# A change to a kernel

A Trainium2 kernel in raw Bass. Each change is traced through the code before it is run; then its result is given, and at the end why.

## The inputs

From the reference program:

~~~python
D_MODEL = 1024
BATCH = 1
SEQ = 256
DEPTH = 2
N_MEM = 256
XA_HEADS = 4
XA_HD = D_MODEL // XA_HEADS
W_A = D_MODEL
H_A = 8
HD_A = W_A // H_A
CONV_A = 4
C_RG = 8.0
W_B = D_MODEL // 2
POOL_WINDOWS = (2, 4, 8, 16)
G_B = len(POOL_WINDOWS)
HD_B = W_B // G_B
IN_AB = 2 * W_A + W_B
OUT_AB = W_A + W_B
CONV_C = 31
D_FF = 3 * D_MODEL
CONV_F = 3
EPS = 1e-6
N_EVEN = (DEPTH + 1) // 2
N_ODD = DEPTH // 2
DEPTH_2 = 1
HEAD_DIM = 64
BLOCK = 128
DIL_PATTERNS = ((128, 1), (512, 4), (2048, 16))
N_DIL_GROUPS = 3
DIL_HEADS_PER_GROUP = 8
DIL_HEADS = N_DIL_GROUPS * DIL_HEADS_PER_GROUP
DIL_WIDTH = DIL_HEADS * HEAD_DIM
DIL_MERGED = DIL_HEADS_PER_GROUP * HEAD_DIM
SWA_WINDOW = 128
SWA_Q_HEADS = 16
SWA_KV_HEADS = 2
SWA_Q_WIDTH = SWA_Q_HEADS * HEAD_DIM
SWA_KV_WIDTH = SWA_KV_HEADS * HEAD_DIM
IN_WIDTHS = (DIL_WIDTH, DIL_WIDTH, DIL_WIDTH, SWA_Q_WIDTH, SWA_KV_WIDTH, SWA_KV_WIDTH, D_MODEL, D_MODEL)
IN_WIDTH = sum(IN_WIDTHS)
MOE_GROUPS = 4
EXPERTS_PER_GROUP = 8
def setup_inputs(seed=0):
    out = dict(first_inputs(seed))
    for name, value in second_inputs(seed + 1).items():
        if name != "x":
            out[name + "_2"] = value
    return out
def setup_inputs(seed=0):
    import zlib
    import numpy as np
    out = dict(_drawn_inputs(seed))
    spreads = {}
    factors = {'a_gate_x_b': 8.0,
     'a_gate_a_b': 8.0,
     'c_norm': 8.501,
     'c_b_pw1': 14.597,
     'c_ln_b': 7.907,
     'c_b_pw2': 2.7,
     'xa_norm': 8.0,
     'xa_mem_norm': 6.512,
     'f_dw_b': 8.106,
     'b_group_2': 8.0,
     'b_router_2': 2.939,
     'c_dw_b': 8.0,
     'c_ln_g': 3.129}
    for name, (base, spread) in spreads.items():
        noise = np.random.default_rng([zlib.crc32(name.encode()), seed]).standard_normal(out[name].shape)
        drawn = base * np.exp(spread * noise) if base else spread * noise
        out[name] = __import__('jax').numpy.asarray(drawn.astype(out[name].dtype))
    for name, factor in factors.items():
        out[name] = (out[name] * factor).astype(out[name].dtype)
    return out
~~~

## The kernel

This version passes the check below. Parts that the changes do not touch are left out, as marked.

~~~python
from contextlib import ExitStack, contextmanager
import numpy as np
import concourse.bass as bass
from concourse import mybir
F32 = mybir.dt.float32
F32R = mybir.dt.float32r
ACT = mybir.ActivationFunctionType
ALU = mybir.AluOpType
AX = mybir.AxisListType
P = 128
T = 256
TT = T // P
D = 1024
KC = D // P
SLAB = 1024
# ... lines 16 to 21 left out
CAP = 64
PAIRS_E = NE // 2
EXPERT = 12
CONV_A, CONV_C, CONV_F = 4, 31, 3
# ... lines 26 to 31 stand in the diff
SLOPES_SWA = [2.0 ** (-8.0 * (h + 1) / 16) for h in range(16)]
PHASES = [("abin", 20), ("k0", 8), ("gates", 4), ("v0", 8), ("about", 12), ("q0", 8), ("wo0", 8),
          ("f0", 3 * FJ), ("pw1", 16), ("k1", 8), ("v1", 8), ("pw2", 8), ("q1", 8), ("wo1", 8),
          ("f1", 3 * FJ), ("win", 62), ("brd", 4), ("brs", 8), ("wout", 8), ("moe", EXPERT * NE)]
S0, _n = {}, 0
for _name, _k in PHASES:
    S0[_name] = _n
# ... lines 39 to 46 left out
C0, _n = {}, 0
for _name, _k in COLS:
# ... lines 49 to 51 left out
USES, USE0 = [], {}
def _uses(name, who):
    USE0[name] = len(USES)
    USES.extend(who)
def _attn_uses(n):
    out = []
    for h in range(n + 1):
        if h < n:
            out += ["a", "a"]
# ... lines 61 to 77 stand in the diff
_uses("v0", "v" * 4)
_uses("q0", "v" * 8)
_uses("x0", _attn_uses(XH))
_uses("f0", "vv" * FJ)
_uses("pw1", "v" * 16)
_uses("k1", "v" * 8)
_uses("v1", "v" * 4)
# ... lines 85 to 98 stand in the diff
    ["ab", "mem", "xa0", "f0", "c", "lnmean", "ln", "xa1", "f1", "final", "mix", "moe", "out"])}
PAIRS = {n: i for i, n in enumerate(["abin", "q0", "f0", "pw1", "q1", "f1", "win", "moe"])}
ACCS = {n: i for i, n in enumerate(["about", "wo0", "f0", "pw2", "wo1", "f1", "brd", "brs", "wout", "moe"])}
KB = 1024
MAP = [("raw", 48), ("wh", 16), ("wl", 16), ("x", 8), ("ah", 8), ("al", 8), ("mh", 8), ("ml", 8),
       ("yh", 12), ("yl", 12), ("arena", 46), ("konst", 6.5), ("cols", 3.25), ("tmp", 7), ("memr", 1)]
OFF, _o = {}, 0
for _name, _k in MAP:
    OFF[_name] = _o
    _o += int(_k * KB)
def glu_slab(base, J, kind, j):
    if kind == "d":
# ... lines 111 to 116 stand in the diff
    def __add__(self, k):
        return At(self.base + k, self.step, self.i)
    def of(self, f):
        a = f(self.base)
        if self.i is None:
            return a
        return self.i * (f(self.base + self.step) - a) + a
# ... lines 124 to 126 left out
    def done(self, ins, sem=None):
        sem = self.chain if sem is None else sem
        if self.last is not None:
            self.before = (self.last, self.count[self.last.name])
        ins.then_inc(sem, 1)
        base, k = self.count.get(sem.name, (None, 0))
        self.count[sem.name] = (base, k + 1)
        self.last = sem
# ... lines 135 to 141 left out
        before = {s.name: self.count.get(s.name, (None, 0))[1] for s in raised}
# ... lines 143 to 152 left out
def program(nc, stream, cols_in, konst_in, masks_in, x_in, mem_in, router_in, out):
    ctx = ExitStack()
    with ctx:
        first_free = (nc.sbuf_base + 63) // 64 * 64
        def sb(name, where, at_kb, shape, dt=F32):
            return nc.alloc_sbuf_tensor_at(name, shape, dt, offset=first_free + OFF[where] + int(at_kb * KB))
        sems = {}
        def S(name):
            if name not in sems:
                sems[name] = ctx.enter_context(nc.semaphore(name))
            return sems[name]
        raw = sb("raw", "raw", 0, [P, RAW, SLAB])
        wh = sb("wh", "wh", 0, [P, SPLIT, SLAB], F32R)
        wl = sb("wl", "wl", 0, [P, SPLIT, SLAB], F32R)
        x = sb("x_res", "x", 0, [P, KC, T])
        ah = sb("ah", "ah", 0, [P, KC, T], F32R)
        al = sb("al", "al", 0, [P, KC, T], F32R)
        mh = sb("mh", "mh", 0, [P, KC, T], F32R)
        ml = sb("ml", "ml", 0, [P, KC, T], F32R)
        yh = sb("yh", "yh", 0, [P, 12, T], F32R)
        yl = sb("yl", "yl", 0, [P, 12, T], F32R)
# ... lines 174 to 190 left out
        cf = sb("cf", "arena", 27, [P, 2, T])
        uf = sb("uf", "arena", 29, [P, 2, T])
        hid = sb("hid", "arena", 31, [P, 2, T])
        q2 = sb("q2", "arena", 0, [P, 20, T])
# ... lines 195 to 202 stand in the diff
        onehot = sb("onehot", "arena", 16, [P, 2, TT, 4 * CAP], F32R)
        silu = sb("silu", "arena", 20, [P, DE])
        hide = sb("hidden_e", "arena", 22, [P, DE])
        ht_hi = sb("hidden_turned_hi", "arena", 24, [P, DE // P, 3 * CAP], F32R)
# ... lines 207 to 231 left out
        rstd_b = sb("rstd_b", "tmp", 5.5, [P, T])
# ... lines 233 to 239 left out
        pw = [ctx.enter_context(nc.psum_tensor(f"pw{n}", [P, 512], F32)) for n in range(4)]
        acc = [ctx.enter_context(nc.psum_tensor(f"acc{n}", [P, 512], F32)) for n in range(4)]
        def acc_of(n):
            return acc[n // 2][:, (n % 2) * T:(n % 2) * T + T]
# ... lines 244 to 247 left out
        raw_in = [S(f"raw_in{n}") for n in range(RAW)]
        w_hi, w_lo_v, w_lo_p = S("w_hi"), S("w_lo_vector"), S("w_lo_pool")
        slab_done, mm_done = S("slab_done"), S("products_done")
        empty_v, empty_a = S("bank_emptied_vector"), S("bank_emptied_scalar")
        acc_full, acc_out = S("sum_full"), S("sum_taken")
        sq_ready, stat_full, ms_ready = S("squares"), S("sums_full"), S("mean_square")
        rstd_ready, diag_ready, bc_full = S("rstd_column"), S("diagonal"), S("spread_full")
        rstd_b_ready = S("rstd_spread")
        pair_hi, pair_lo = S("a_hi"), S("a_lo")
        block = ctx.enter_context(nc.Block())
        def wait_split(eng, s):
            if s.base % 2 == 0:
                eng.wait_ge(w_lo_v, s.of(lambda n: n // 2 + 1))
            else:
                eng.wait_ge(w_lo_p, s.of(lambda n: (n + 1) // 2))
        def wait_slab(eng, s):
            eng.wait_ge(slab_done, s.of(lambda n: n + 1))
        def wait_emptied(eng, u):
            eng.wait_ge(empty_v if USES[u] == "v" else empty_a, emptied(u))
        def wait_acc(eng, phase, n):
            n |= 1
            if n < KC - 1:
                eng.wait_ge(acc_full, (KC - 1) * ACCS[phase] + n + 1)
            else:
                wait_slab(eng, At(S0[phase] + dict(PHASES)[phase] - 1))
        def wait_new_x(eng, phase, c):
            eng.wait_ge(acc_out, KC * ACCS[phase] + c + 1)
# ... lines 275 to 290 left out
        def glu_steps(J):
            trips = (J - 6) // 4
            return trips, 4 + 4 * trips
        @block.sync
        def _(sp):
# ... lines 296 to 312 stand in the diff
            def outputs_at(p):
                return [S0["moe"] + EXPERT * (2 * p + e) + 8 + k for e in range(2) for k in range(4)]
            for n, d in enumerate(inputs_at(0)):
                load(At(S0["moe"] + n), At(d))
            with sp.Fori(0, PAIRS_E - 1) as i:
# ... lines 318 to 321 left out
            sp.wait_ge(S("overflow_known"), 1)
            over = sp.value_load(overflow[0:1, 0:1], min_val=0, max_val=1)
            with sp.If(over > 0):
                for s in range(NSLAB - 2, NSLAB):
                    wait_split(sp, At(s))
                with sp.Fori(0, NE) as i:
                    sp.wait_ge(S("dense_down"), i + 1)
# ... lines 329 to 331 left out
            sp.wait_ge(S("x_final"), KC)
            sp.dma_start(out, x[:]).then_inc(S("out_done"), 16)
            sp.wait_ge(S("out_done"), 16)
        @block.scalar
        def _(act):
            A = Program(act, S("scalar_chain"))
# ... lines 338 to 347 stand in the diff
                    A.done(act.activation(sq[:, c, :], src[:, c, :], ACT.Square), sq_ready)
                    if gain is not None:
                        A.done(act.activation(ah[:, c, :], src[:, c, :], ACT.Copy, scale=col(gain, c)), pair_hi)
# ... lines 351 to 372 left out
            for n in range(20):
# ... lines 374 to 376 left out
                if 10 <= n < 18:
                    wait_emptied(act, USE0["abin"] + n - 10)
# ... lines 379 to 387 left out
            for n in range(4):
                split(At(S0["gates"] + n + AHEAD))
                for h in (2 * n, 2 * n + 1):
# ... lines 391 to 396 left out
                    A.done(act.activation(t[2 + h % 2][:], pw[u % 4][:, T:2 * T], ACT.Tanh, bias=hba[:, h:h + 1],
                                          scale=0.5), empty_a)
                    A.fence()
                    A.done(act.activation(a_t[:, h, :], t[2 + h % 2][:], ACT.Exp, bias=n4sp[:, h:h + 1],
                                          scale=n4sp[:, h:h + 1]))
                    A.done(act.activation(z[:, 8 + h, :], t[2 + h % 2][:], ACT.Tanh, bias=p4sp[:, h:h + 1],
                                          scale=p4sp[:, h:h + 1]), S("gates_through"))
                wait_emptied(act, USE0["gates"] + 3 * n + 2)
# ... lines 405 to 412 left out
            def row_splits(phase):
                for n in range(dict(PHASES)[phase]):
                    split(At(S0[phase] + n + AHEAD))
            def cross(l):
                name, n_u = f"x{l}", USE0[f"x{l}"]
                for h in range(XH + 1):
# ... lines 419 to 424 left out
                    if h >= 1:
                        for qt in range(TT):
                            k = x_turn(h - 1) + qt
                            act.wait_ge(mm_done, MM0[name] + k + 1)
# ... lines 429 to 432 left out
                        act.wait_ge(mm_done, MM0[name] + k + 1)
# ... lines 434 to 436 left out
            def glu(name, J):
                base = S0[name]
                def step(j, i=None):
                    def slab(kind):
# ... lines 441 to 444 left out
                    act.wait_ge(S(name + "_conv"), (jj + 1).of(lambda n: n))
# ... lines 446 to 448 left out
                    act.wait_ge(S(name + "_hidden"), (jj + 1).of(lambda n: n))
                    A.done(act.activation(yh[:, j % 4, :], hid[:, j % 2, :], ACT.Copy), S(name + "_hid_hi"))
                trips, rest = glu_steps(J)
# ... lines 452 to 470 left out
            def glu_tanh(c):
                wait_emptied(act, USE0["pw1"] + 2 * c + 1)
# ... lines 473 to 484 left out
            for c in range(KC):
                act.wait_ge(S("ln_scaled"), c + 1)
                A.done(act.activation(cv[:, c, :], cv[:, c, :], ACT.Silu, bias=col("c_ln_b", c),
                                      scale=col("c_ln_g", c)), S("ln_silu"))
                A.fence()
                A.done(act.activation(yh[:, c, :], cv[:, c, :], ACT.Copy), S("ln_hi"))
            row_splits("pw2")
            squares(x, lambda c: wait_new_x(act, "pw2", c), "xa_norm1")
            row_splits("q1")
            cross(1)
            row_splits("wo1")
            squares(x, lambda c: wait_new_x(act, "wo1", c), "f_norm1")
# ... lines 497 to 508 stand in the diff
                        at, n = (0, P) if qt == 0 else (3 * P, 2 * P)
                        act.wait_ge(S("attn2_max"), 2 * m + qt + 1)
                        s_ap = sc[:, m % 2, at:at + n * groups(kind)]
                        A.fence()
                        if kind == "s":
                            A.done(act.activation(esink[:, qt:qt + 1], col("sinks", h), ACT.Exp,
# ... lines 515 to 535 stand in the diff
            row_splits("wout")
            squares(x, lambda c: wait_new_x(act, "wout", c))
            for j in range(4):
                act.wait_ge(S("h_turned"), j + 1)
                A.done(act.activation(htok_hi[:, j // 2, 512 * (j % 2):512 * (j % 2) + 512], pw[j][:, :], ACT.Copy),
# ... lines 541 to 548 left out
            def gather_hi(j):
                act.wait_ge(S("gathered"), (j + 1).of(lambda n: n))
# ... lines 551 to 559 left out
            def turned_hi(p):
                act.wait_ge(S("hidden_turned"), (p + 1).of(lambda n: n))
                A.done(act.activation(both_of_pairs(ht_hi[:]), pw[2][:, :].rearrange("p (n e s) -> p n e s", n=4, e=2),
                                      ACT.Copy), S("hidden_turned_hi"))
            def back_out(p):
                act.wait_ge(S("slots_turned"), (p + 1).of(lambda n: n))
                A.done(act.activation(back[:, p.base % 2, :], pw[3][:, 0:T], ACT.Copy), S("slots_turned_out"))
            def period(p, i):
                pp = per_trip(p, i)
                for n in range(24 if p else 16):
# ... lines 570 to 579 left out
                    if n == 15:
                        wait_slab(act, s)
                        if p:
                            act.wait_ge(S("hidden_done"), pp.of(lambda n: n))
# ... lines 584 to 609 left out
            squares(x, lambda c: wait_new_x(act, "moe", c))
        @block.gpsimd
        def _(pool):
            G = Program(pool, S("pool_chain"))
            def split(s):
# ... lines 615 to 621 stand in the diff
                    split(At(s + k + AHEAD))
            def rstd(name, mean=False):
                pool.wait_ge(ms_ready, NORMS[name] + 1)
                G.fence()
# ... lines 626 to 637 left out
            for n in range(8):
                split(At(S0["k0"] + n + AHEAD))
                if n % 2 == 0:
                    g = n // 2
                    wait_emptied(pool, USE0["abin"] + 16 + g)
                    src = z[:, 16 + g, :]
                    for j in range(g + 1):
# ... lines 645 to 648 left out
                        src = dst
# ... lines 650 to 664 left out
            def glu(name, J):
                base = S0[name]
                def step(j, i=None):
# ... lines 668 to 674 left out
                    pool.wait_ge(S(name + "_hid_hi"), (jj + 1).of(lambda n: n))
                    G.done(pool.tensor_tensor(yl[:, j % 4, :], hid[:, j % 2, :], yh[:, j % 4, :].bitcast(F32),
                                              ALU.subtract), S(name + "_hid_lo"))
                trips, rest = glu_steps(J)
# ... lines 679 to 711 left out
        def _(dve):
            V = Program(dve, S("vector_chain"))
            def split(s):
# ... lines 715 to 721 stand in the diff
                    split(At(s + k + AHEAD))
            def norm_mean(name, eps=EPS):
                dve.wait_ge(stat_full, NORMS[name] + 1)
                V.fence()
                V.done(dve.tensor_scalar(ms, acc[0][:, 0:2], 1.0 / D, eps, ALU.mult, ALU.add), ms_ready)
            def norm_spread(name, dst):
                dve.wait_ge(rstd_ready, NORMS[name] + 1)
# ... lines 729 to 731 left out
                dve.wait_ge(bc_full, NORMS[name] + 1)
# ... lines 733 to 740 left out
            def take_sums(phase, bias=None):
                for c in range(KC):
                    if phase != "moe":
                        wait_acc(dve, phase, c)
# ... lines 745 to 752 left out
            def col_out(name, n, dst, scale=None, by=None, slab=None):
                u = USE0[name] + n
                wait_slab(dve, At(S0[name] + (n if slab is None else slab)))
                b = pw[u % 4][:, 0:T]
                if by is None:
                    ins = dve.tensor_copy(dst, b)
                elif scale is None:
                    ins = dve.tensor_tensor(dst, b, by, ALU.mult)
                else:
                    ins = dve.scalar_tensor_tensor(dst, b, scale, by, ALU.mult, ALU.mult)
                V.done(ins, empty_v)
# ... lines 764 to 850 left out
            def values_out(name, half):
                wait_slab(dve, At(S0[name] + 4 * half + 3))
# ... lines 853 to 884 left out
            def cross(l):
                name, n_u = f"x{l}", USE0[f"x{l}"]
                for h in range(XH + 1):
                    if h < XH:
# ... lines 889 to 894 left out
                        for qt in range(TT):
                            wait_emptied(dve, n_u + x_score(h) + qt)
# ... lines 897 to 906 left out
            def glu(name, J):
# ... lines 908 to 940 left out
                def up(j, jj, s, u):
                    wait_slab(dve, s)
                    if j >= 2:
                        dve.wait_ge(S(name + "_hid_lo"), (jj + -1).of(lambda n: n))
# ... lines 945 to 947 left out
                    dve.wait_ge(S(name + "_act"), (jj + 1).of(lambda n: n))
# ... lines 949 to 952 left out
                trips, rest = glu_steps(J)
# ... lines 954 to 975 left out
            def conv_taps(lo, hi):
                for m in range(lo, hi):
                    c, k = m % 2 + 2 * (m // (2 * CONV_C)), (m // 2) % CONV_C
                    w = col("c_dw_w", c * CONV_C + k)
                    src = hpad[:, c, k:k + T]
# ... lines 981 to 1043 left out
            norm_mean("final")
            norm_spread("final", rstd_b[:])
            V.fence()
            for c in range(KC):
# ... lines 1048 to 1054 stand in the diff
                for k in ([0, 1, 2] if n == 2 else [n] if n > 2 else []):
                    if k < 12:
                        col_out("win", k, q2[:, k, :], 0.125, rstd_b[:])
                    elif k < 24:
                        col_out("win", k, k2[:, k - 12, :], by=rstd_b[:])
                    elif k < 32:
                        col_out("win", k, q2[:, k - 12, :], 0.125, rstd_b[:])
                    elif k < 44:
                        if k % 4 == 3:
                            b = (k - 32) // 4
                            wait_slab(dve, At(S0["win"] + k))
# ... lines 1066 to 1069 left out
                    elif k == 44:
                        col_out("win", 38, k2[:, 12, :], by=rstd_b[:], slab=44)
                    elif k == 45:
                        wait_slab(dve, At(S0["win"] + 45))
                        for q in range(TT):
# ... lines 1075 to 1097 stand in the diff
                               S("attn2_max") if kind == "d" else None)
# ... lines 1099 to 1104 stand in the diff
                        r = rec[:, qt:qt + 1]
                        if kind == "s":
                            V.fence()
                            V.done(dve.tensor_tensor(den[:, qt:qt + 1], den[:, qt:qt + 1], esink[:, qt:qt + 1],
                                                     ALU.add))
                        V.fence()
                        V.done(dve.reciprocal(r, den[:, qt:qt + 1]))
# ... lines 1112 to 1131 stand in the diff
            for c in range(KC):
                dve.wait_ge(S("mixed_hi"), c + 1)
                V.done(dve.scalar_tensor_tensor(yl[:, c, :], gt[:, c, :], 0.5, yh[:, c, :].bitcast(F32),
                                                ALU.mult, ALU.subtract), S("mixed_lo"))
            splits(S0["wout"], 8)
# ... lines 1137 to 1217 left out
            def make_onehot(g):
                if g.base >= 2:
                    dve.wait_ge(S("slots_turned"), g.of(lambda n: 2 * n - 2))
# ... lines 1221 to 1227 left out
            def gather_lo(j):
                dve.wait_ge(S("gathered_hi"), (j + 1).of(lambda n: n))
# ... lines 1230 to 1234 left out
            def y_lo(pp, h):
                dve.wait_ge(S("expert_out_hi"), pp.of(lambda n: 2 * n + h + 1))
# ... lines 1237 to 1239 left out
            def turned_lo(p):
                dve.wait_ge(S("hidden_turned_hi"), (p + 1).of(lambda n: n))
# ... lines 1242 to 1245 left out
            def period(p, i):
                pp = per_trip(p, i)
                for n in range(24 if p else 16):
# ... lines 1249 to 1257 left out
                    if n == 12:
                        dve.wait_ge(S("slots_turned_out"), (pp + 1).of(lambda n: n))
# ... lines 1260 to 1263 left out
                    if n == 15:
                        dve.wait_ge(S("silu"), (pp + 1).of(lambda n: n))
                        if p:
                            dve.wait_ge(S("hidden_turned"), pp.of(lambda n: n))
                        dve.wait_ge(S("slot_gates"), (pp + 1).of(lambda n: 2 * n))
# ... lines 1269 to 1300 left out
        def _(pe):
# ... lines 1302 to 1321 left out
            def drain(u):
                for who, sem in (("v", empty_v), ("a", empty_a)):
                    if u and emptied(u - 1, who):
                        pe.wait_ge(sem, emptied(u - 1, who))
            def col_slab(s, u, hi, lo, wait_n=None, first_ready=None):
                wait_split(pe, s)
                if wait_n is not None:
                    pe.wait_ge(empty_v, wait_n)
                for k in range(KC):
                    if first_ready is not None:
                        first_ready(k)
                    last = tile3(pw[u % 4][:, 0:T], s, k, hi[:, k, :], lo[:, k, :], k == 0, k == KC - 1)
                last.then_inc(slab_done, 1)
            def col_phase(name, n, hi, lo, ready=None, hook=None, straight=None, s_off=0, u_off=0):
                s0, u0 = S0[name] + s_off, USE0[name] + u_off
                straight = straight or (8 if n == 8 else 4)
                v0 = emptied(u0 - 1, "v") if u0 else 0
                drain(u0)
                for k in range(straight):
                    col_slab(At(s0 + k), u0 + k, hi, lo, v0 + k - 3 if k >= 4 else None, ready if k == 0 else None)
                    if hook:
                        hook(k)
                if n > straight:
                    with pe.Fori(0, (n - straight) // 4) as i:
                        for j in range(straight, straight + 4):
                            col_slab(At(s0 + j, 4, i), u0 + j, hi, lo, i * 4 + (v0 + j - 3))
            def row_slab(s, k, first, last, start_acc=None):
                wait_split(pe, s)
                for n in range(KC):
                    ins = tile3(acc_of(n), s, n, yh[:, k, :], yl[:, k, :], first and n % 2 == 0, last,
                                skip_group_check=True)
                    if last and n < KC - 1:
                        ins.then_inc(acc_full, 1)
                ins.then_inc(slab_done, 1)
            def row_phase(name, order, ready, norm):
                if ACCS[name]:
                    pe.wait_ge(acc_out, KC * ACCS[name])
                if norm is not None:
                    pe.wait_ge(rstd_b_ready, NORMS[norm] + 1)
                for n, k in enumerate(order):
                    ready(k)
                    row_slab(At(S0[name] + n), k, n == 0, n == len(order) - 1)
            def pair_ready(pair):
                return lambda k: pe.wait_ge(pair_lo, KC * PAIRS[pair] + k + 1)
            def values(s0, u0, hi, lo, half):
                for kk in range(4):
                    s = At(s0 + 4 * half + kk)
                    wait_split(pe, s)
                    if kk == 0:
                        for q in range(TT):
                            wait_emptied(pe, u0 + 2 * half + q - 4)
# ... lines 1373 to 1383 left out
            def cross(l):
                name, n_u = f"x{l}", USE0[f"x{l}"]
                wait_emptied(pe, n_u - 1)
                for h in range(XH + 1):
                    if h < XH:
                        for qt in range(TT):
# ... lines 1390 to 1394 left out
                            last.then_inc(mm_done, 1)
                    if h >= 1:
                        g = h - 1
                        for qt in range(TT):
# ... lines 1399 to 1404 left out
                            last.then_inc(mm_done, 1)
# ... lines 1406 to 1413 left out
                        last.then_inc(mm_done, 1)
            def h_cols(h, dc):
                return slice(h * 256 + dc * P, h * 256 + dc * P + P)
            def glu(name, J, pair, hook=None):
                base, u0 = S0[name], USE0[name]
                v0 = emptied(u0 - 1, "v")
                drain(u0)
                def bank_free(j, jj, kind):
                    if j < 2:
                        return
                    pe.wait_ge(empty_v, (jj + -2).of(lambda n: v0 + 2 * n + (1 if kind == "g" else 2)))
                def row(j, jj, s, last=False):
                    pe.wait_ge(S(name + "_hid_lo"), (jj + 1).of(lambda n: n))
                    row_slab(s, j % 4, j == 0, last)
                def step(j, i=None):
# ... lines 1429 to 1436 left out
                    if j >= 2:
                        if j == 2:
                            pe.wait_ge(acc_out, KC * ACCS[name])
                            pe.wait_ge(rstd_b_ready, NORMS[name] + 1)
                        row(j - 2, jj + -2, g + 2)
                trips, rest = glu_steps(J)
# ... lines 1443 to 1460 left out
            def sq_sums_mem():
                pe.wait_ge(rstd_b_ready, NORMS["ab"] + 1)
                sq_sums("mem")
            col_phase("abin", 20, ah, al, pair_ready("abin"), abin_hook, straight=8)
            col_phase("k0", 8, mh, ml, lambda k: pe.wait_ge(S("m_lo"), k + 1))
# ... lines 1466 to 1487 left out
            def cross_layer(l):
# ... lines 1489 to 1491 left out
                row_phase(f"wo{l}", range(8),
                          lambda k: wait_emptied(pe, USE0[f"x{l}"] + x_turn(k // 2) + 2), f"xa{l}")
# ... lines 1494 to 1498 left out
            col_phase("k1", 8, mh, ml, lambda k: pe.wait_ge(S("m_lo"), KC + k + 1))
            for half in range(2):
                values(S0["v1"], USE0["v1"], mh, ml, half)
            pe.wait_ge(rstd_b_ready, NORMS["c"] + 1)
# ... lines 1503 to 1506 left out
            row_phase("pw2", range(8), lambda k: pe.wait_ge(S("ln_lo"), k + 1), "ln")
# ... lines 1508 to 1519 left out
            for q in range(TT):
                wait_emptied(pe, u + q - 4)
                dst, slot, tk = pw[(u + q) % 4][:, 0:P], s.base % SPLIT, slice(q * P, q * P + P)
                for k in range(KC):
                    w = slice(k * P, k * P + P)
                    pe.matmul(dst, ah[:, k, tk], wh[:, slot, w], start=(k == 0), stop=False)
# ... lines 1526 to 1550 stand in the diff
                        for kt in range(2):
# ... lines 1552 to 1558 stand in the diff
                    for g in range(G_):
                        va = 512 * g + 64 * h if kind == "d" else 1536 + 64 * (h // 8)
                        dst = pw[u % 4][half:half + 64, :]
                        pe.matmul(dst[:, 0:T], v2[:, 0, va:va + 64], pt2[:, g, 0:T], start=(g == 0), stop=False,
                                  skip_group_check=True)
# ... lines 1564 to 1571 stand in the diff
            pe.wait_ge(S("router_in"), 16)
            pe.wait_ge(S("h_ready"), KC)
            for q in range(TT):
                for c in range(KC):
# ... lines 1576 to 1582 stand in the diff
                                        hf[:, 4 * (j % 2) + n, (j // 2) * P:(j // 2) * P + P], ident[:])
                last.then_inc(S("h_turned"), 1)
            pe.wait_ge(S("chosen"), 1)
# ... lines 1586 to 1605 left out
            def turn(p):
                pe.wait_ge(S("hidden_done"), (p + 1).of(lambda n: n))
# ... lines 1608 to 1625 left out
            def scatter(p, i):
                pp = per_trip(p, i)
                pe.wait_ge(S("expert_out_lo"), pp.of(lambda n: 2 * n + 2))
                pe.wait_ge(S("slots_turned_out"), (pp + 1).of(lambda n: n))
# ... lines 1630 to 1645 left out
            def period(p, i):
                pp = per_trip(p, i)
                if p:
                    pe.wait_ge(S("hidden_done"), pp.of(lambda n: n))
                if p % 2 == 0:
                    pe.wait_ge(S("gathered_lo"), pp.of(lambda n: 2 * n + 4))
                par = p // 2 % 2
                for n in range(16):
# ... lines 1654 to 1661 left out
                    if n == 3 and p >= 1:
                        if p >= 2:
                            pe.wait_ge(S("expert_out_lo"), pp.of(lambda n: 2 * n - 2))
# ... lines 1665 to 1671 left out
                    if n == 7 and p < 14:
                        if p % 2 == 0:
                            pe.wait_ge(S("onehot"), pp.of(lambda n: n + 4))
                        if p:
                            pe.wait_ge(S("slot_gates"), pp.of(lambda n: 2 * n))
                        gather(At(4 + 2 * p, 8 if i is not None else 0, i))
                    if n == 9 and p < 14:
                        if p >= 1:
                            pe.wait_ge(S("hidden_turned_lo"), pp.of(lambda n: n))
                        gather(At(5 + 2 * p, 8 if i is not None else 0, i))
                    if n == 11:
                        if p < 14:
                            pe.wait_ge(S("gathered_lo"), pp.of(lambda n: 2 * n + 5))
                        turn_slots(pp)
                if p >= 1:
                    pe.wait_ge(S("hidden_turned_lo"), pp.of(lambda n: n))
                    if p < 14:
                        pe.wait_ge(S("gathered_lo"), pp.of(lambda n: 2 * n + 6))
                    pe.wait_ge(S("slots_turned_out"), (pp + 1).of(lambda n: n))
                    pe.wait_ge(S("slot_gates"), (pp + 1).of(lambda n: 2 * n))
# ... lines 1692 to 1738 left out
            sq_sums("out")
            norm_spread("out")
def x_score(h):
# ... lines 1742 to 1754 stand in the diff
        return n // 2, n // 2, 64 * (n % 2)
    return 12 + h % 8, 12, 64 * (h // 8)
def mixed_at(kind, h):
    return (h // 2, 64 * (h % 2)) if kind == "d" else (4 + h % 8, 64 * (h // 8))
# ... lines 1759 to 1777 left out
def _layout(i):
# ... lines 1779 to 1792 left out
    win = [_col_slabs(qd), _col_slabs(kd), _col_slabs(qs), _value_slabs(vd), _col_slabs(ks), _col_slabs(vs),
# ... lines 1794 to 1846 left out
def kernel(**inputs):
# ... lines 1848 to 1851 left out
    for name, a in _layout(inputs).items():
        arrays[f"in_{name}"] = np.ascontiguousarray(a)
        args.append(nc.dram_tensor(f"in_{name}", a.shape, F32, kind="ExternalInput").ap())
    args.append(nc.dram_tensor("out", (P, KC, T), F32, kind="ExternalOutput").ap())
# ... lines 1856 to 1858 left out
~~~

## The check

Each version is built for the chip and then run in the instruction-level simulator with its race detector on. The run must end, and the outputs must be finite and agree with the reference within bounds. A version can fail by a data race, a semaphore race, a deadlock, NaN or inf, wrong values, a read of memory that it has not written, or a refusal by the build. The simulator fills memory that was never written with NaN and refuses most reads of bytes that still belong to an earlier tile.

## Change 1, to the kernel above

~~~diff
--- before.py
+++ after.py
@@ -26,6 +26,7 @@
 XH = 4
 POOLS = (2, 4, 8, 16)
 RAW = 12
+HALF = RAW // 2
 SPLIT = 4
 AHEAD = 3
 SLOPES_DIL = [2.0 ** (-8.0 * (h + 1) / 24) for h in range(24)]
@@ -61,17 +62,29 @@
         if h >= 1:
             out += ["a", "a", "v"]
     return out
-HEADS2 = [("d", h) for h in range(8)] + [("s", h) for h in range(16)]
+HEADS2 = [("d", h) for h in range(8)] + [("s", h // 2 + 8 * (h % 2)) for h in range(16)]
 def groups(kind):
     return 3 if kind == "d" else 1
-def _attn2_uses():
-    out = []
-    for n in range(len(HEADS2) + 1):
-        if n < len(HEADS2):
-            out += ["v"] * (2 * groups(HEADS2[n][0]))
-        if n >= 1:
-            out += ["a"] * groups(HEADS2[n - 1][0]) + ["v"]
-    return out
+def fill2(m):
+    if m < 8:
+        return [("win", 46 + 2 * m), ("win", 47 + 2 * m)]
+    if m in (9, 10):
+        return [("brd", 2 * m - 18), ("brd", 2 * m - 17)]
+    if m >= 12 and m % 2 == 0:
+        return [("brs", (m - 12) // 2)]
+    return []
+A2, A2MM, _a2 = {}, {}, []
+for _m in range(len(HEADS2) + 1):
+    _steps = []
+    if _m < len(HEADS2):
+        _steps += [(("score", _m, _q, _g), "v") for _q in range(TT) for _g in range(groups(HEADS2[_m][0]))]
+    _steps += [(("fill", _n), "v") for _p, _n in fill2(_m) if _p == "win"]
+    if _m >= 1:
+        _steps += [(("turn", _m - 1, _g), "a") for _g in range(groups(HEADS2[_m - 1][0]))] + [(("mix", _m - 1), "v")]
+    for _key, _who in _steps:
+        A2[_key] = len(_a2)
+        A2MM[_key] = sum(1 for _k in A2 if _k[0] != "fill")
+        _a2.append(_who)
 _uses("abin", "v" * 20)
 _uses("k0", "v" * 8)
 _uses("gates", "aav" * 4)
@@ -85,14 +98,14 @@
 _uses("q1", "v" * 8)
 _uses("x1", _attn_uses(XH))
 _uses("f1", "vv" * FJ)
-_uses("win", "v" * (32 + 6 + 3 + 16))
-_uses("attn2", _attn2_uses())
+_uses("win", "v" * (32 + 6 + 3))
+_uses("attn2", _a2)
 def emptied(u, who=None):
     who = who or USES[u]
     return sum(1 for w in USES[:u + 1] if w == who)
 MM0 = {}
 _n = 0
-for _name, _k in (("x0", len(_attn_uses(XH))), ("x1", len(_attn_uses(XH))), ("attn2", len(_attn2_uses()))):
+for _name, _k in (("x0", len(_attn_uses(XH))), ("x1", len(_attn_uses(XH))), ("attn2", sum(1 for _k in A2 if _k[0] != "fill"))):
     MM0[_name] = _n
     _n += _k
 NORMS = {n: i for i, n in enumerate(
@@ -111,6 +124,20 @@
         return base + (6 + 3 * j if j <= J - 3 else 3 * J - (J - j))
     g = 2 * j if j < 2 else 4 + 3 * (j - 2)
     return base + g + (kind == "u")
+SHORT0, SHORT1 = -(-S0["win"] // RAW) * RAW, S0["moe"] // RAW * RAW
+def slot_of(s):
+    return s % (HALF if SHORT0 <= s < SHORT1 else RAW)
+def fills_of(s):
+    if s < SHORT0:
+        return s // RAW + 1
+    if s < SHORT1:
+        return SHORT0 // RAW + (s - SHORT0) // HALF + 1
+    return s // RAW + 1 + ((SHORT1 - SHORT0) // HALF - (SHORT1 - SHORT0) // RAW if s % RAW < HALF
+                           else -((SHORT1 - SHORT0) // RAW))
+def back_to_same(s):
+    if SHORT0 + HALF <= s < SHORT1 + HALF:
+        return HALF
+    return SHORT1 - SHORT0 + RAW if SHORT1 + HALF <= s < SHORT1 + RAW else RAW
 class At:
     def __init__(self, base, step=0, i=None):
         self.base, self.step, self.i = base, step, i
@@ -195,8 +222,8 @@
         k2 = sb("k2", "arena", 20, [P, 13, T])
         v2 = sb("v2", "arena", 33, [P, TT, 1664])
         gt = sb("gt", "mh", 0, [P, 16, T])
-        sc = sb("sc", "ah", 0, [P, 2, 9 * P])
-        pt2 = sb("pt2", "ah", 9, [P, 3, 3 * P])
+        sc = sb("sc", "raw", 24, [P, 2, 9 * P])
+        pt2 = sb("pt2", "raw", 33, [P, 3, 3 * P])
         hf = sb("hf", "arena", 37, [P, KC, T])
         htok_hi = sb("h_by_token_hi", "arena", 0, [P, TT, D], F32R)
         htok_lo = sb("h_by_token_lo", "arena", 8, [P, TT, D], F32R)
@@ -296,17 +323,23 @@
             def load(s, d=None):
                 b, d = s.base, d or s
                 if b >= RAW:
-                    wait_split(sp, s + -RAW)
+                    wait_split(sp, s + -back_to_same(b))
+                if b == SHORT1 + HALF:
+                    sp.wait_ge(S("attn2_hi"), len(HEADS2))
                 src = stream[d.base] if d.i is None else \
                     stream[bass.ds(d.i * d.step + d.base, 1), :, :].rearrange("a p n -> (a p) n")
-                sp.dma_start(raw[:, b % RAW, :], src).then_inc(raw_in[b % RAW], 16)
+                sp.dma_start(raw[:, slot_of(b), :], src).then_inc(raw_in[slot_of(b)], 16)
             for s in range(2 * RAW):
                 load(At(s))
-            trips = S0["moe"] // RAW - 2
-            with sp.Fori(0, trips) as i:
+            with sp.Fori(0, SHORT0 // RAW - 2) as i:
                 for j in range(RAW):
                     load(At(2 * RAW + j, RAW, i))
-            for s in range(RAW * (trips + 2), S0["moe"]):
+            for s in range(SHORT0, SHORT0 + RAW):
+                load(At(s))
+            with sp.Fori(0, (SHORT1 - SHORT0) // RAW - 1) as i:
+                for j in range(RAW):
+                    load(At(SHORT0 + RAW + j, RAW, i))
+            for s in range(SHORT1, S0["moe"]):
                 load(At(s))
             def inputs_at(p):
                 return [S0["moe"] + EXPERT * (2 * p + e) + k for e in range(2) for k in range(8)]
@@ -338,10 +371,10 @@
             def split(s):
                 if s.base >= NSLAB:
                     return
-                act.wait_ge(raw_in[s.base % RAW], s.of(lambda n: 16 * (n // RAW + 1)))
+                act.wait_ge(raw_in[slot_of(s.base)], s.of(lambda n: 16 * fills_of(n)))
                 if s.base >= SPLIT:
                     wait_slab(act, s + -SPLIT)
-                A.done(act.activation(wh[:, s.base % SPLIT, :], raw[:, s.base % RAW, :], ACT.Copy), w_hi)
+                A.done(act.activation(wh[:, s.base % SPLIT, :], raw[:, slot_of(s.base), :], ACT.Copy), w_hi)
             def squares(src, ready, gain=None, name=None):
                 for c in range(KC):
                     ready(c)
@@ -497,12 +530,11 @@
             glu("f1", FJ)
             squares(x, lambda c: wait_new_x(act, "f1", c))
             squares(x, lambda c: act.wait_ge(S("x_normed"), c + 1), "g_mix")
-            for n in range(62):
+            for n in range(46):
                 split(At(S0["win"] + n + AHEAD))
-                if n >= 46:
-                    wait_emptied(act, USE0["win"] + n - 46 + 41)
-                    A.done(act.activation(gt[:, n - 46, :], gt[:, n - 46, :], ACT.Tanh, scale=0.5), S("mix_gates"))
             for m in range(len(HEADS2) + 1):
+                for phase, n in fill2(m)[:1]:
+                    split(At(S0[phase] + n + AHEAD))
                 if m < len(HEADS2):
                     kind, h = HEADS2[m]
                     for qt in range(TT):
@@ -515,21 +547,28 @@
                                                   bias=nmax[:, qt:qt + 1]))
                         A.done(act.activation(s_ap, s_ap, ACT.Exp, bias=nmax[:, qt:qt + 1],
                                               accum_out=den[:, qt:qt + 1]), S("attn2_exp"))
+                for phase, n in fill2(m)[1:]:
+                    split(At(S0[phase] + n + AHEAD))
+                if 1 <= m <= 8:
+                    for _, n in fill2(m - 1):
+                        wait_emptied(act, USE0["attn2"] + A2["fill", n])
+                        A.done(act.activation(gt[:, n - 46, :], gt[:, n - 46, :], ACT.Tanh, scale=0.5),
+                               S("mix_gates"))
                 if m >= 1:
                     kind, h = HEADS2[m - 1]
                     for g in range(groups(kind)):
-                        k = a_turn(m - 1) + g
-                        act.wait_ge(mm_done, MM0["attn2"] + k + 1)
-                        A.done(act.activation(pt2[:, g, :], pw[(USE0["attn2"] + k) % 4][:, 0:3 * P], ACT.Copy),
+                        key = ("turn", m - 1, g)
+                        act.wait_ge(mm_done, MM0["attn2"] + A2MM[key])
+                        A.done(act.activation(pt2[:, g, :], pw[(USE0["attn2"] + A2[key]) % 4][:, 0:3 * P], ACT.Copy),
                                empty_a)
-                    k = a_turn(m - 1) + groups(kind)
+                    key = ("mix", m - 1)
                     c, half = mixed_at(kind, h)
-                    act.wait_ge(mm_done, MM0["attn2"] + k + 1)
-                    A.done(act.activation(yh[half:half + 64, c, :], pw[(USE0["attn2"] + k) % 4][half:half + 64, 0:T],
-                                          ACT.Copy), S("attn2_hi"))
+                    act.wait_ge(mm_done, MM0["attn2"] + A2MM[key])
+                    A.done(act.activation(yh[half:half + 64, c, :],
+                                          pw[(USE0["attn2"] + A2[key]) % 4][half:half + 64, 0:T], ACT.Copy),
+                           S("attn2_hi"))
             act.dma_start(rk[:], router_in).then_inc(S("router_in"), 16)
-            row_splits("brd")
-            row_splits("brs")
+            split(At(S0["brs"] + 7 + AHEAD))
             for c in range(KC):
                 act.wait_ge(S("mixed"), c + 1)
                 A.done(act.activation(yh[:, c, :], gt[:, c, :], ACT.Copy, scale=0.5), S("mixed_hi"))
@@ -615,7 +654,7 @@
                 if s.base >= NSLAB or s.base % 2 == 0:
                     return
                 pool.wait_ge(w_hi, s.of(lambda n: n + 1))
-                G.done(pool.tensor_tensor(wl[:, s.base % SPLIT, :], raw[:, s.base % RAW, :],
+                G.done(pool.tensor_tensor(wl[:, s.base % SPLIT, :], raw[:, slot_of(s.base), :],
                                           wh[:, s.base % SPLIT, :].bitcast(F32), ALU.subtract), w_lo_p)
             def splits(s, n):
                 for k in range(n):
@@ -715,7 +754,7 @@
                 if s.base >= NSLAB or s.base % 2 == 1:
                     return
                 dve.wait_ge(w_hi, s.of(lambda n: n + 1))
-                V.done(dve.tensor_tensor(wl[:, s.base % SPLIT, :], raw[:, s.base % RAW, :],
+                V.done(dve.tensor_tensor(wl[:, s.base % SPLIT, :], raw[:, slot_of(s.base), :],
                                          wh[:, s.base % SPLIT, :].bitcast(F32), ALU.subtract), w_lo_v)
             def splits(s, n):
                 for k in range(n):
@@ -1048,7 +1087,7 @@
                 V.done(dve.scalar_tensor_tensor(x[:, c, :], x[:, c, :], col("final_norm", c), rstd_b[:],
                                                 ALU.mult, ALU.mult), S("x_normed"))
             normed_pair("mix", "win", "g_mix")
-            for n in range(62):
+            for n in range(46):
                 split(At(S0["win"] + n + AHEAD))
                 if n == 2:
                     norm_spread("mix", rstd_b[:])
@@ -1075,23 +1114,29 @@
                             u = USE0["win"] + 39 + q
                             V.done(dve.tensor_scalar(v2[:, q, 1536:1664], pw[u % 4][:, 0:P], rcol[:, q:q + 1],
                                                      None, ALU.mult), empty_v)
-                    else:
-                        col_out("win", 41 + k - 46, gt[:, k - 46, :], by=rstd_b[:], slab=k)
+            def branch_out(phase, first):
+                for c in range(KC):
+                    wait_acc(dve, phase, c)
+                    V.done(dve.scalar_tensor_tensor(gt[:, first + c, :], gt[:, first + c, :], 1.0, acc_of(c),
+                                                    ALU.add, ALU.mult), acc_out)
             dve.wait_ge(S("masks_in"), 16)
+            wait_split(dve, At(SHORT0 - 1))
             for m in range(len(HEADS2) + 1):
+                for phase, n in fill2(m)[:1]:
+                    split(At(S0[phase] + n + AHEAD))
                 if m < len(HEADS2):
                     kind, h = HEADS2[m]
                     G_ = groups(kind)
                     for qt in range(TT):
                         at, nk = (0, P) if qt == 0 else (3 * P, 2 * P)
                         for g in range(G_):
-                            k = a_score(m) + qt * G_ + g
+                            key = ("score", m, qt, g)
                             slope = SLOPES_DIL[8 * g + h] if kind == "d" else SLOPES_SWA[h]
-                            dve.wait_ge(mm_done, MM0["attn2"] + k + 1)
+                            dve.wait_ge(mm_done, MM0["attn2"] + A2MM[key])
                             V.done(dve.scalar_tensor_tensor(
                                 sc[:, m % 2, at + g * nk:at + g * nk + nk],
                                 masks[:, g if kind == "d" else 3, (0 if qt == 0 else P):(P if qt == 0 else 3 * P)],
-                                -slope, pw[(USE0["attn2"] + k) % 4][:, 0:nk], ALU.mult, ALU.add), empty_v)
+                                -slope, pw[(USE0["attn2"] + A2[key]) % 4][:, 0:nk], ALU.mult, ALU.add), empty_v)
                         V.fence()
                         mx = nmax[:, qt:qt + 1]
                         V.done(dve.tensor_reduce(mx, sc[:, m % 2, at:at + G_ * nk], AX.X, ALU.max, negate=True),
@@ -1099,6 +1144,9 @@
                         if kind == "s":
                             V.fence()
                             V.done(dve.tensor_scalar(mx, mx, nsink[:, h:h + 1], None, ALU.min), S("attn2_max"))
+                for phase, n in fill2(m)[1:]:
+                    split(At(S0[phase] + n + AHEAD))
+                if m < len(HEADS2):
                     for qt in range(TT):
                         at, nk = (0, P) if qt == 0 else (3 * P, 2 * P)
                         dve.wait_ge(S("attn2_exp"), 2 * m + qt + 1)
@@ -1112,20 +1160,23 @@
                         V.fence()
                         s_ap = sc[:, m % 2, at:at + G_ * nk]
                         V.done(dve.tensor_scalar(s_ap, s_ap, r, None, ALU.mult), S("attn2_prob"))
+                for phase, n in fill2(m):
+                    if phase == "win":
+                        wait_slab(dve, At(S0["win"] + n))
+                        u = USE0["attn2"] + A2["fill", n]
+                        V.done(dve.tensor_tensor(gt[:, n - 46, :], pw[u % 4][:, 0:T], rstd_b[:], ALU.mult), empty_v)
                 if m >= 1:
                     kind, h = HEADS2[m - 1]
-                    k = a_turn(m - 1) + groups(kind)
+                    u = USE0["attn2"] + A2["mix", m - 1]
                     c, half = mixed_at(kind, h)
                     dve.wait_ge(S("attn2_hi"), m)
-                    V.done(dve.tensor_tensor(yl[half:half + 64, c, :], pw[(USE0["attn2"] + k) % 4][half:half + 64, 0:T],
+                    V.done(dve.tensor_tensor(yl[half:half + 64, c, :], pw[u % 4][half:half + 64, 0:T],
                                              yh[half:half + 64, c, :].bitcast(F32), ALU.subtract), empty_v)
-            dve.wait_ge(S("mix_gates"), 16)
-            for phase, first in (("brd", 0), ("brs", 8)):
-                splits(S0[phase], dict(PHASES)[phase])
-                for c in range(KC):
-                    wait_acc(dve, phase, c)
-                    V.done(dve.scalar_tensor_tensor(gt[:, first + c, :], gt[:, first + c, :], 1.0, acc_of(c),
-                                                    ALU.add, ALU.mult), acc_out)
+                if m == 11:
+                    dve.wait_ge(S("mix_gates"), 16)
+                    branch_out("brd", 0)
+            split(At(S0["brs"] + 7 + AHEAD))
+            branch_out("brs", 8)
             V.fence()
             for c in range(KC):
                 V.done(dve.tensor_tensor(gt[:, c, :], gt[:, c, :], gt[:, 8 + c, :], ALU.add), S("mixed"))
@@ -1526,25 +1577,39 @@
                     pe.matmul(dst, ah[:, k, tk], wl[:, slot, w], start=False, stop=False)
                     last = pe.matmul(dst, al[:, k, tk], wh[:, slot, w], start=False, stop=(k == KC - 1))
             last.then_inc(slab_done, 1)
-            col_phase("win", 16, ah, al, s_off=46, u_off=41)
             n_u = USE0["attn2"]
+            def branch_slab(phase, n):
+                if n == 0:
+                    pe.wait_ge(acc_out, KC * ACCS[phase])
+                    if phase == "brd":
+                        pe.wait_ge(rstd_b_ready, NORMS["mix"] + 1)
+                wait_emptied(pe, n_u + A2["mix", 2 * n + 1 + (8 if phase == "brs" else 0)])
+                row_slab(At(S0[phase] + n), n + (4 if phase == "brs" else 0), n == 0,
+                         n == dict(PHASES)[phase] - 1)
             for m in range(len(HEADS2) + 1):
                 if m < len(HEADS2):
                     kind, h = HEADS2[m]
                     for qt in range(TT):
                         nk = P * (qt + 1)
                         for g in range(groups(kind)):
-                            u = n_u + a_score(m) + qt * groups(kind) + g
+                            u = n_u + A2["score", m, qt, g]
                             qc, kc, half = heads_at(kind, h, g)
                             wait_emptied(pe, u - 4)
                             pe.matmul(pw[u % 4][:, 0:nk], q2[half:half + 64, qc, qt * P:qt * P + P],
                                       k2[half:half + 64, kc, 0:nk], start=True, stop=True).then_inc(mm_done, 1)
+                for phase, n in fill2(m):
+                    if phase == "win":
+                        u = n_u + A2["fill", n]
+                        wait_emptied(pe, u - 4)
+                        col_slab(At(S0["win"] + n), u, ah, al)
+                    else:
+                        branch_slab(phase, n)
                 if m >= 1:
                     kind, h = HEADS2[m - 1]
                     G_ = groups(kind)
                     pe.wait_ge(S("attn2_prob"), 2 * m)
                     for g in range(G_):
-                        u = n_u + a_turn(m - 1) + g
+                        u = n_u + A2["turn", m - 1, g]
                         wait_emptied(pe, u - 4)
                         b, s_ap = pw[u % 4], sc[:, (m - 1) % 2, :]
                         pe.transpose(b[:, 0:P], s_ap[:, g * P:g * P + P], ident[:])
@@ -1552,7 +1617,7 @@
                             a = 3 * P + g * 2 * P + kt * P
                             last = pe.transpose(b[:, (1 + kt) * P:(2 + kt) * P], s_ap[:, a:a + P], ident[:])
                         last.then_inc(mm_done, 1)
-                    u = n_u + a_turn(m - 1) + G_
+                    u = n_u + A2["mix", m - 1]
                     wait_emptied(pe, u - 4)
                     wait_emptied(pe, u - 1)
                     c, half = mixed_at(kind, h)
@@ -1564,8 +1629,7 @@
                         last = pe.matmul(dst[:, P:T], v2[:, 1, va:va + 64], pt2[:, g, T:3 * P], start=False,
                                          stop=(g == G_ - 1), skip_group_check=True)
                     last.then_inc(mm_done, 1)
-            row_phase("brd", range(4), lambda k: wait_emptied(pe, n_u + a_turn(2 * k + 1) + 3), "mix")
-            row_phase("brs", range(4, 12), lambda k: wait_emptied(pe, n_u + a_turn(8 + 8 + k - 4) + 1), None)
+            branch_slab("brs", 7)
             row_phase("wout", range(8), lambda k: pe.wait_ge(S("mixed_lo"), k + 1), None)
             sq_sums("moe")
             norm_spread("moe")
@@ -1576,7 +1640,7 @@
                     last = pe.matmul(acc[1][:, 64 * q:64 * q + 36], hf[:, c, q * P:q * P + P], rw[:, c, :],
                                      start=(c == 0), stop=(c == KC - 1))
             last.then_inc(S("router_full"), 1)
-            drain(USE0["attn2"] + len(_attn2_uses()))
+            drain(USE0["attn2"] + len(_a2))
             for j in range(4):
                 for n in range(4):
                     last = pe.transpose(pw[j][:, n * P:n * P + P],
@@ -1742,13 +1806,6 @@
     return 0 if h == 0 else 2 + 5 * (h - 1)
 def x_turn(h):
     return 2 + 5 * h + (2 if h < XH - 1 else 0)
-def a_score(m):
-    n = 0
-    for k in range(m):
-        n += 2 * groups(HEADS2[k][0]) + (groups(HEADS2[k - 1][0]) + 1 if k >= 1 else 0)
-    return n
-def a_turn(m):
-    return a_score(m + 1) + (2 * groups(HEADS2[m + 1][0]) if m + 1 < len(HEADS2) else 0)
 def heads_at(kind, h, g):
     if kind == "d":
         n = 8 * g + h
~~~

### Trace

**1. Hunks in order.**
- `HALF` = 6.
- `HEADS2` interleaves the s heads. `fill2`, `A2` and `A2MM` replace `_attn2_uses`. "win" uses drop from 57 to 41, and the `MM0` count omits fills.
- `SHORT0`, `SHORT1`, `slot_of`, `fills_of` and `back_to_same` are the new raw ring arithmetic.
- `sc` and `pt2` move from "ah" to "raw" at 24 and 33 KB.
- The SP loads are split into ranges, with an `attn2_hi` wait at slab 354.
- Scalar: the split slot, 46 win trips, then fills, gate tanh, turns and mixes in the m loop, and one trailing split.
- Pool and Vector: the raw slot.
- Vector: `branch_out`, `wait_split(SHORT0 - 1)`, splits in two places, fill outputs, and brd taken at m == 11.
- PE: `branch_slab`, interleaved fills, and new bank indices. The helpers `a_score` and `a_turn` are removed.

**2. Numbers.** With FJ = 3072/128 = 24, S0 is f1 196, win 268, brd 330, brs 334, wout 342, moe 350. `SHORT0` = 276 and `SHORT1` = 348, so the span is 72.

**3. Are ring slots and fill counts right?** Slabs 0..275 give each slot 23 fills. Slab 276 uses slot 0 with 23+0+1 = 24. Slab 347 uses slot 5 with 23+11+1 = 35. Slab 348 uses slot 0 with 29+1+6 = 36, the next count. Slab 354 uses slot 6 with 29+1-6 = 24, also the next after 23.
`back_to_same`: 276 goes back 12 to 264 (slot 0), 282 back 6 to 276, 348 back 6 to 342 (342%6 = 0), 354 back 84 to 270 (slot 6), and 360 back 12. All match.

**4. Do the SP loops cover every slab once?** The first `Fori` has 21 trips, 24..275. Then come explicit 276..287, five trips 288..347, and 348 and 349. Moe inputs follow from 350, so 354 is met at n = 4. Each body of the five trips holds j and j+6 on one slot; the second waits for the split of the first. In `of`, loop bases plus step stay in one linear region: f1 splits end at 267+3 = 270, and moe bases are at least 350. Each slot is refilled only after its previous slab is split, so no later increment can meet an earlier `raw_in` wait.

**5. Do `sc` and `pt2` collide with live raw slots?** `sc` is 2·1152·4 = 9216 B, at 24..33 KB. `pt2` is 4608 B, at 33..37.5 KB. Both lie in slots 6 to 9, inside 48 KB. Last users are slabs 270..275. The vector engine runs `wait_split(dve, At(SHORT0 - 1))`, slab 275, so `w_lo_p` ≥ 138; Pool's odd reads are complete, and Scalar's reads precede them through `w_hi`. The vector's own even read, 274, lies at n = 3, with later `slab_done` waits that cover it. Scalar's first `pt2` write follows `mm_done` of turn(0), which follows Vector's score writes.

**6. Release of the region.** Load 354 waits `attn2_hi` ≥ 24. Scalar raises the 24th after `mm_done` of mix 23, when PE has read `sc` and `pt2`. Can this wait hold up slabs that attention needs? Loads before it reach 353, while attention and brs use only up to 341 and split at most 344. No cycle.

**7. Bank indices.** m = 0: scores 0..5, fills 6, 7. m = 1: scores 8..13, fills 14, 15, turns 16..18, mix 19. Vector raises `empty_v` in the order scores, fills, mix, as in `A2`. `A2MM` counts non-fill keys through its own key, matching the PE increments; fills raise `slab_done`. Turn 18 waits for use 14, a fill emptied by Vector in m = 1 after exp(1), which needs no turn. Score 23 in m = 2 waits for mix 19. The first scores wait for win uses 37..40. Same-bank reuse is therefore closed by `wait_emptied(pe, u - 4)`.

**8. Split order and deadlock.** The 46-trip loop ends at split 316. m = 0 splits 317 and 318, m = 7 331 and 332, m = 9 333 and 334, m = 10 335 and 336, m = 12 337, m = 24 343, then 344. `row_splits("wout")` starts at 345. No gap.
- Split 318 waits for slab 314, PE's first fill at m = 0. Scalar reaches it after exp(0), and Vector issues its `w_hi` wait after both maxima; PE needs only scores emptied.
- Split 334 waits for brd 0, executed at m = 9 after the scores. Its operands are mix 1 and splits made by m = 6.
- Split 336 waits for brd 2 at m = 10, which needs mix 5.
- Split 338 (start of m = 14) waits for brs 0 at m = 12.
- Split 344 waits for brs 6 at m = 24.
None waits on its own engine's future.

**9. Branch readiness.** For brd n, k = n and mixes up to index 2n+1 are needed. s heads now run 0, 8, 1, 9, ..., and `mixed_at` puts h and h+8 in chunk 4+h, so brs n needs index 2n+9, which the code names. brs 6 at m = 24 needs 21; brs 7 needs 23 and comes after the loop. Slopes, sinks, keys and values are indexed by h, so reordering keeps the values.

**10. Accumulator banks.** brd waits `acc_out` ≥ 48 and the mix norm. Vector takes it at m = 11 after `mix_gates` ≥ 16, reached at Scalar's m = 8. PE starts brs at m = 12 with `acc_out` ≥ 56. `wait_acc` rounds to the second half of a bank, so no bank is read during writing. pw matmuls between row slabs touch other banks and clear no accumulator bits; the Trainium skill's PSUM page limits a first-matmul clear to its own bank and quadrants.

**11. Moved reads.** Fills read `ah` and `al` through m = 7; `sc` and `pt2` have left them. `rstd_b` remains the mix spread until the moe norm. gt[n-46] is written by Vector, read by Scalar after `wait_emptied`, then by Vector after `mix_gates`. The `sc` half written for m was last read by turn(m-2), earlier in PE order than the awaited score(m); the TensorE page states that matmuls complete in order.

**12. `sc` values.** Is any `sc` byte exponentiated unwritten? For d, 3·128 + 3·256 = 1152 columns, all written. For s, the ranges 0..127 and 384..639 are both written and read.

**13. Unseen.** Homes of `den`, `nmax` and `rk`, Pool's split calls around win, and the overflow branch's raw reloads are left out. Nothing printed places them in conflict.

**14. Weighing.** No printed line yields a fault. The riskiest new access is `sc` over raw slots 6 to 8, closed at entry by `wait_split(dve, At(SHORT0 - 1))` and at exit by `sp.wait_ge(S("attn2_hi"), len(HEADS2))`. The forecast is a pass, with residual risk in the omitted lines.

Verdict before the run: it passes the check (chance of passing: 86 in 100).

### Result

The version passed the check.

## Why change 1 passed

A near version deadlocked:

~~~text
DeadlockException: Deadlock detected!
simulate(): machine quiescent with 34 timeline(s) still parked — deadlock:
  core 0 I-14331: parked on SemWait { wait: SyncWait { sync_type: semaphore, id: 117, ant_name: Some("bank_emptied_vector"), wait_mode: sem_ge_imm, wait_value: Some(226), wait_reg: None }, receive_overhead_ns: 29 }
  core 0 I-17943: parked on SemWait { wait: SyncWait { sync_type: semaphore, id: 114, ant_name: Some("w_lo_pool"), wait_mode: sem_ge_reg, wait_value: None, wait_reg: Some("SP_tmp_402") }, receive_overhead_ns: 0 }
[cut]
~~~

From that version to this one:

~~~diff
--- before.py
+++ after.py
@@ -534,4 +534,6 @@
                 split(At(S0["win"] + n + AHEAD))
             for m in range(len(HEADS2) + 1):
+                for phase, n in fill2(m)[:1]:
+                    split(At(S0[phase] + n + AHEAD))
                 if m < len(HEADS2):
                     kind, h = HEADS2[m]
@@ -546,5 +548,5 @@
                         A.done(act.activation(s_ap, s_ap, ACT.Exp, bias=nmax[:, qt:qt + 1],
                                               accum_out=den[:, qt:qt + 1]), S("attn2_exp"))
-                for phase, n in fill2(m):
+                for phase, n in fill2(m)[1:]:
                     split(At(S0[phase] + n + AHEAD))
                 if 1 <= m <= 8:
@@ -1121,5 +1123,5 @@
             wait_split(dve, At(SHORT0 - 1))
             for m in range(len(HEADS2) + 1):
-                for phase, n in fill2(m):
+                for phase, n in fill2(m)[:1]:
                     split(At(S0[phase] + n + AHEAD))
                 if m < len(HEADS2):
@@ -1143,4 +1145,7 @@
                             V.fence()
                             V.done(dve.tensor_scalar(mx, mx, nsink[:, h:h + 1], None, ALU.min), S("attn2_max"))
+                for phase, n in fill2(m)[1:]:
+                    split(At(S0[phase] + n + AHEAD))
+                if m < len(HEADS2):
                     for qt in range(TT):
                         at, nk = (0, P) if qt == 0 else (3 * P, 2 * P)
~~~

The place most easily broken is the slab split inside the attention loop. Scalar can reach `S("attn2_exp")` for a query tile only after Vector has taken that tile's scores and raised `attn2_max`. At m = 0 the fills split slabs 317 and 318. Vector skips odd 317, and for 318 it waits for `w_hi` ≥ 319.

The near version put both Vector splits before the scores, and both Scalar splits after exp. Vector waits for Scalar's copy of 318; Scalar waits for `attn2_max`, which Vector raises only after the scores. That is a cycle.

The message fits: before attention, `bank_emptied_vector` counts 225, so 226 is the first score emptied. PE's score use 4 waits for exactly that. The parked `w_lo_pool` wait is likely the SP load of 323, behind unsplit 317; the message does not name the slab.

Here `fill2(m)[:1]` comes before the scores on both engines. On Vector, `fill2(m)[1:]` follows the `attn2_max` increments and precedes the `attn2_exp` waits; on Scalar it follows exp. Scalar's split of 318 also needs slab 314, PE's first fill. PE reaches that once Vector has taken the scores. The deciding rule comes from the code: each in-order stream must raise what its partner needs to reach an increment before waiting for that increment.

The trace in hindsight. The forecast was right. Step 8 decided it: it places split 318 after exp(0) on Scalar and notes that "Vector issues its w_hi wait after both maxima", the very order the near version lacked. One detail of step 5 is off: slots 6 to 9 were last filled by slabs 270 to 273, while 274 and 275 lie in slots 10 and 11, outside `sc` and `pt2`. Waiting for slab 275 covers them all, so its conclusion stands. The pass settles, for the simulator, the doubts of step 13 about the homes of `den`, `nmax` and `rk` and about Pool's unprinted split calls. Whether the test input entered the overflow branch is not shown, so its raw reloads stay open. Step 13 rested on left-out lines. No chip run is shown.

To carry over. When weight splits are interleaved with a loop in which two engines already hand results back and forth, list the waits and increments of both in issue order for the first trip, and check that neither engine waits for a split that its partner issues only after a result this engine has yet to produce.
